# A change to a kernel

A Trainium2 kernel in raw Bass. Each change is traced through the code before it is run; then its result is given, and at the end why.

## The inputs

From the reference program:

~~~python
D_MODEL = 1024
BATCH = 1
SEQ = 256
DEPTH = 2
HEAD_DIM = 64
CHUNK = 64
FOX_HEADS = 4
FOX_BLOCK = 128
GLA_HEADS = 4
GLA_LOWRANK = 16
GLA_TAU = 16.0
RET_HEADS = 4
ROPE_THETA = 10000.0
SSD_HEADS = 8
SSD_GROUPS = 2
SSD_STATE = 64
SSD_CONV = 4
SSD_INNER = SSD_HEADS * HEAD_DIM
SSD_CONV_CH = SSD_INNER + 2 * SSD_GROUPS * SSD_STATE
FOX_W = FOX_HEADS * HEAD_DIM
GLA_W = GLA_HEADS * HEAD_DIM
RET_W = RET_HEADS * HEAD_DIM
N_BRANCH = 4
FFN_HIDDEN = ((8 * D_MODEL + 3 * 256 - 1) // (3 * 256)) * 256
NORM_EPS = 1e-6
IN_SPLITS = (FOX_W, FOX_W, FOX_W, FOX_HEADS,
             GLA_W, GLA_W, GLA_W, GLA_LOWRANK, GLA_W,
             RET_W, RET_W, RET_W, RET_W,
             SSD_INNER, SSD_CONV_CH, SSD_HEADS,
             N_BRANCH * D_MODEL)
N_IN = sum(IN_SPLITS)
N_BRANCHES = 4
BRANCH_WIDTH = D_MODEL // N_BRANCHES
MOBA_HEADS = 4
MOBA_HEAD_DIM = BRANCH_WIDTH // MOBA_HEADS
MOBA_BLOCK = 256
MOBA_TOPK = 3
Q_BLOCK = 128
CONV_WIDTH = 3
DIFF_HEADS = 4
def setup_inputs(seed=0):
    out = dict(first_inputs(seed))
    for name, value in second_inputs(seed + 1).items():
        if name != "x":
            out[name + "_2"] = value
    return out
def setup_inputs(seed=0):
    import zlib
    import numpy as np
    out = dict(_drawn_inputs(seed))
    spreads = {}
    factors = {'fox_qn': 3.825,
     'fox_kn': 5.695,
     'gla_norm': 2.858,
     'ret_norm': 2.851,
     'ssd_conv_b': 3.059,
     'diff_lambda_2': 2.89,
     'ssd_norm': 2.985,
     'diff_subln_g_2': 3.668,
     'pool_scale_2': 2.999,
     'ffn_norm_g_2': 2.861}
    for name, (base, spread) in spreads.items():
        noise = np.random.default_rng([zlib.crc32(name.encode()), seed]).standard_normal(out[name].shape)
        drawn = base * np.exp(spread * noise) if base else spread * noise
        out[name] = jnp.asarray(drawn.astype(out[name].dtype))
    for name, factor in factors.items():
        out[name] = (out[name] * factor).astype(out[name].dtype)
    return out
~~~

## The kernel

This version passes the check below. Parts that the changes do not touch are left out, as marked.

~~~python
import math
from contextlib import ExitStack
import numpy as np
import concourse.bass as bass
from concourse import mybir
F32 = mybir.dt.float32
F32R = mybir.dt.float32r
I32 = mybir.dt.int32
U32 = mybir.dt.uint32
ALU = mybir.AluOpType
ACT = mybir.ActivationFunctionType
AX = mybir.AxisListType.X
P = 128
D = 1024
S = 256
KT = D // P
NT = S // P
# ... lines 18 to 25 left out
FB = 256
RAW = 6
HI = 3
# ... lines 29 to 55 left out
    at = 0
# ... lines 57 to 61 left out
    return np.eye(P, dtype=np.float32)
# ... lines 63 to 78 left out
def parameter_block(v):
# ... lines 80 to 88 left out
    half = lambda m: np.concatenate([twice(m), none(1)], 2)
# ... lines 90 to 99 left out
    at, out = 0, []
# ... lines 101 to 123 left out
def block_chunks(wa, wb, wd):
    J = wa.shape[1] // FB
    both = np.concatenate([wa.reshape(D, J, FB), wb.reshape(D, J, FB)], 2).reshape(D, J * 2 * FB)
# ... lines 127 to 177 left out
def program(nc, a, out, stop=99):
    ctx = ExitStack()
    with ctx:
# ... lines 181 to 185 left out
        top = [base + (-base) % 64]
        def sb(name, shape, dtype=F32, at=None):
            size = int(np.prod(shape[1:])) * 4
            if at is None:
                at = top[0]
                top[0] += size + (-size) % 32
                assert top[0] <= base + room, (name, top[0] - base, room)
            return nc.alloc_sbuf_tensor_at(name, shape, dtype, offset=at)
        ring_at = top[0]
# ... lines 195 to 202 stand in the diff
        g_at = top[0]
        gates = sb("gates", [P, NT, 4096])
        ghi = sb("ghi", [P, 2, NT, P], F32R, at=u_at)
        glo = sb("glo", [P, 2, NT, P], F32R, at=u_at + 2048)
        ghi2 = sb("ghi2", [P, 2, NT, P], F32R, at=u_at + 16384)
# ... lines 208 to 213 stand in the diff
        y = sb("y", [P, D], at=u_at + 11264)
        mhi = sb("mhi", [P, KT, S], F32R, at=u_at + 4096)
        mlo = sb("mlo", [P, KT, S], F32R, at=u_at + 16384 + 4096)
        hrow = sb("hrow", [P, NT, D], at=g_at)
        rope_t = sb("rope_t", [P, 3, NT, 8, 32], at=g_at + 8192)
        sq = sb("sq", [P, NT, 512], at=g_at + 16384)
        fgain = sb("fgain", [P, D], at=g_at + 16384)
        NC = max(v[0] + v[1] for v in CST.values())
        cst = sb("cst", [P, NC])
        def C(name, lo_=0, n=None):
            at, w = CST[name]
            return cst[:, at + lo_:at + (w if n is None else lo_ + n)]
        ident_t = sb("ident_t", [P, P])
# ... lines 227 to 236 left out
        nstat = sb("nstat", [P, 8])
        type1_at = top[0]
        nar_at = top[0]
        wsm = sb("wsm", [P, L1, KT, 28])
        wsm_lo = sb("wsm_lo", [P, L1, KT, 28], F32R, at=nar_at)
# ... lines 242 to 247 left out
        E = sb("E", [P, 6, 256])
# ... lines 249 to 269 left out
        top[0] = type1_at
# ... lines 271 to 284 left out
        top[0] = max(type1_end, type2_end)
        ybT = sb("ybT", [P, 2, S], at=u_at + 4 * 2560)
        plT = sb("plT", [P, 2, S], at=u_at + 4 * 2560 + 2048)
        yrows = [[sb(f"y{i}_{part}", [P, 2, S], F32R, at=at_ + 2048 * (part == "lo")) for part in ("hi", "lo")]
                 for i, at_ in ((1, u_at + 28672), (2, u_at + 12288), (3, kq2_at + 4096))]
# ... lines 290 to 328 left out
        if top[0] > base + room:
            raise ValueError("SBUF")
        bank = [ctx.enter_context(nc.psum_tensor(f"bank{i}", [P, 512], F32)) for i in range(8)]
        X = [4, 5, 6, 7]
# ... lines 333 to 336 left out
        def sem(name):
            return ctx.enter_context(nc.semaphore(name))
        full = [sem(f"bank_full{i}") for i in range(8)]
        free = [sem(f"bank_free{i}") for i in range(8)]
        raw_full = [sem(f"raw_full{i}") for i in range(RAW)]
        hi_ready = sem("hi_ready")
        lo_ready = sem("lo_ready")
        w_used = sem("w_used")
        half_done = sem("half_done")
        up_done = sem("branch_half_done")
        x_loaded, cst_loaded, par_loaded = sem("x_loaded"), sem("cst_loaded"), sem("par_loaded")
        narrow_rounded, narrow_split, glab_loaded = sem("narrow_rounded"), sem("narrow_split"), sem("glab_loaded")
        ident_loaded, bias_loaded = sem("ident_loaded"), sem("bias_loaded")
        par2_loaded, rows_out, bias_in, fgain_in, stored = (sem(n) for n in
            ("par2_loaded", "bias_rows_out", "bias_in", "final_gain_in", "stored"))
        narrow_loaded, tiles_set = sem("narrow_loaded"), sem("constant_tiles_set")
        tri_ready = sem("triangles_ready")
        strips_zeroed = sem("strips_zeroed")
        angles_ready, rot_ready, rates_ready = sem("angles_ready"), sem("rotary_ready"), sem("rates_ready")
        lam_summed, lam_exp = sem("lambda_sums"), sem("lambda_exp")
        first_in = [sem(f"first_weights_in{i}") for i in range(3)]
# ... lines 358 to 363 stand in the diff
        rows_gained = sem("rows_gained")
        pick_ready = sem("pick_ready")
        gather_hi = sem("gather_hi")
        normal_out, slots_zeroed, places_ready, slots_filled = (sem(n) for n in
            ("normal_rows_out", "slots_zeroed", "places_ready", "slots_filled"))
        pulsed = sem("pool_pulsed")
        rows_normal, root_ready = sem("rows_normal"), sem("final_root_ready")
        slot_in, xg_in, y_out, rows_back, x_summed = (sem(n) for n in
            ("slot_in", "gathered_rows_in", "expert_rows_out", "expert_rows_back", "x_summed"))
        moe_gain_in = sem("moe_gain_in")
        dve_link, act_link, pool_link = sem("vector_link"), sem("scalar_link"), sem("pool_link")
# ... lines 375 to 380 left out
        T = {name: sem(name) for name in STEPS}
        def at(name, l, n=1):
            return l * STEPS[name] + n
        uses, fulls = [0] * 8, [0] * 8
        USE, FULL, CH, FFB, HALF = {}, {}, {}, {}, {}
        UPS = {}
        def gbank(n, t, k=None):
            return 2 * ((n + (k is not None and k[0] == "mix2")) % 2) + t
# ... lines 389 to 396 left out
        def branch_of(j):
            n, kt = divmod(j, 10)
# ... lines 399 to 401 left out
        def claim(key, *banks, streamed=False):
            for b in banks:
                uses[b] += 1
                USE[key, b] = uses[b]
                if not streamed:
                    fulls[b] += 1
                    FULL[key, b] = fulls[b]
        phases = []
# ... lines 410 to 414 left out
        phases = phases[:2 * stop]
# ... lines 416 to 418 left out
        for k in phases:
# ... lines 420 to 425 left out
            if k[0] in ("mix1", "mix2"):
# ... lines 427 to 439 left out
                if k[0] == "mix1":
                    for i in range(1, ny):
                        claim((k, "yT", i), X[i % 4])
                    for n in range(2):
                        for br in range(4):
                            claim((k, "up", n, br), *up_banks(k, n, br), streamed=True)
# ... lines 446 to 448 left out
                for i in range(4):
                    claim((k, "mT", i), mbank(k, i))
                claim((k, "out"), 0, 1, 2, 3, streamed=True)
# ... lines 452 to 454 left out
            else:
                J = FFJ[k[0]]
                FFB[k] = ffb
                if k[0] == "moe":
                    claim((k, "logits"), X[0])
                    claim((k, "router"), X[0])
                    claim((k, "rank"), X[1])
                    claim((k, "gather"), 2, 3)
                    u0, f0 = list(uses), list(fulls)
                    for j in range(J):
                        claim((k, "U", j), j % 2, streamed=True)
                        if j == J - 1:
                            claim((k, "next"), 2, 3)
                        claim((k, "T", j), j % 2)
                    claim((k, "D"), X[0], X[1], streamed=True)
                    JU, JF = [m - n for m, n in zip(uses, u0)], [m - n for m, n in zip(fulls, f0)]
                    HALF[k, "last"] = len(HALF) + 1
                    claim((k, "turned"), X[2])
                    for b in (2, 3):
                        uses[b], fulls[b] = uses[b] - 1, fulls[b] - 1
                    claim((k, "scatter"), X[2], X[3], 2, 3)
# ... lines 476 to 484 stand in the diff
                    ffb += 2 * J
                    last_x = [(b, USE[(k, "D"), b] + 1) for b in X]
# ... lines 487 to 492 stand in the diff
            return USE[key, b]
        def ev(key, b):
            return USE[key, b] + 1
        def fl(key, b):
            return FULL[key, b]
        def ybank(k, i):
            return X[i % 4] if k[0] == "mix1" else X[2] if i in (0, 2) else X[3]
        def yrow(k, kt, part):
            if k[0] == "mix2" and kt > 1:
                return yrows[kt // 2 - 1][part][:, kt % 2, :]
            return (xhi, xlo)[part][:, 8 + kt if kt < 2 else kt - 2, :]
        def branch_sem(k, j):
            return (w_used, CH[k] + 32 + j // 4 + 1) if j % 4 == 3 else (up_done, UPS[k, j])
        def strips(a):
            return zs[:, a].rearrange("p t (j s) -> p t s j", s=32)
        def walk(eng, J, u0, tr, u1, dn, middle=None, late=lambda: None):
            u0(0, 0, 0)
            u1(0, 0, 1)
            u0(1, 0, 2)
            tr(0, 0)
            u1(1, 0, 3)
            dn(0, 0, 4)
            n = (J - 3) // 2
            def blocks(first, end):
                with eng.Fori(first, end) as it:
                    for j in (1, 2):
                        u0(j + 1, it, 2 + 3 * j)
                        tr(j, it)
                        u1(j + 1, it, 3 + 3 * j)
                        dn(j, it, 4 + 3 * j)
            if middle is None:
                blocks(0, n)
            else:
                blocks(0, n // 2)
                middle()
                blocks(n // 2, n)
            for j in range(1 + 2 * n, J - 1):
                u0(j + 1, 0, 2 + 3 * j)
                tr(j, 0)
                u1(j + 1, 0, 3 + 3 * j)
                dn(j, 0, 4 + 3 * j)
            late()
            tr(J - 1, 0)
            dn(J - 1, 0, 3 * J - 1)
        def job_walk(eng, J, first, last, u0, tr, u1, dn, behind, late, after=lambda j: None):
# ... lines 538 to 575 left out
        def _(sp):
# ... lines 577 to 582 left out
            def fetch(c, src, e=0, per=0):
                if c >= RAW:
                    sp.wait_ge(w_used, c - RAW + 1 + per * e)
                sp.dma_start(raw[:, c % RAW, :], src).then_inc(raw_full[c % RAW], 16)
# ... lines 587 to 618 left out
        def _(pe):
            mm = nc.tensor.matmul
            ident = ident_t[:, :]
            def tr(dst, src):
                return nc.tensor.transpose(dst, src, ident)
            def gemm_half(banks, c, k0, start, stop, it=0, middle=lambda: None):
                s, h = c % RAW, c % HI
                if c > 0:
                    pe.wait_ge(lo_ready, c + 1 + 6 * it)
                for k in range(4):
                    if c == 0 and k < 3:
                        pe.wait_ge(first_lo, k + 1)
                    elif c == 0:
                        pe.wait_ge(lo_ready, 1)
                    if k == 2:
                        middle()
                    for t in range(NT):
                        tok = slice(t * P, t * P + P)
                        wh, wl = (w[:, i, k * 512:k * 512 + 512] for w, i in ((hi, h), (lo, s)))
                        mm(bank[banks[t]][:, :], xhi[:, k0 + k, tok], wh, start=start and k == 0, stop=False)
                        mm(bank[banks[t]][:, :], xlo[:, k0 + k, tok], wh, start=False, stop=False)
                        last = mm(bank[banks[t]][:, :], xhi[:, k0 + k, tok], wl, start=False, stop=stop and k == 3)
                last.then_inc(w_used, 1)
            def gemm_rows(banks, c, lhs, first, final, it=0, by_half=False, by_columns=False, middle=lambda: None):
                s, h = c % RAW, c % HI
                pe.wait_ge(lo_ready, c + 1 + 6 * it)
                def part(k, t, n):
# ... lines 646 to 680 left out
            def norm(k, tiles):
# ... lines 682 to 689 left out
            def next_norm(k):
                if k in NEXT and NEXT[k][2] != "moe":
                    norm(NEXT[k], (0, 1))
            def rest_of_norm(k):
                key = ("norm", k[1], k[0])
                pe.wait_ge(free[X[1]], ev(key, X[1]))
                if READY[key] is not None:
                    norm(key, (2, 3))
# ... lines 698 to 866 left out
            def strip_scores(k, keys, width, r):
                def part(hs, cols, qs, ks, done):
# ... lines 869 to 951 left out
            def mixer(k):
# ... lines 953 to 958 left out
                def branch_pair(br):
# ... lines 960 to 966 left out
                    for n in range(2):
                        banks = up_banks(k, n, br)
                        for b in banks:
                            pe.wait_ge(free[b], use((k, "up", n, br), b))
# ... lines 971 to 978 left out
                        last.then_inc(up_done if n == 0 else w_used, 1)
                def merged_columns(half):
                    pe.wait_ge(T[name], at(name, l, 2 * half + 2))
                    for i in (2 * half, 2 * half + 1):
                        transposes_to((k, "mT", i), mbank(k, i), [u[:, t, (2 * i + j) * P:(2 * i + j + 1) * P] for j in range(2) for t in range(NT)])
                def branches():
                    c = c0 + 2 * nb
                    for j in range(4 * ny):
                        n, br, kt = branch_of(j)
                        banks, starts, ends = up_banks(k, n, br), j == 0 or branch_end(j - 1), branch_end(j)
                        s, h, o = (c + j // 4) % RAW, (c + j // 4) % HI, j % 4 * 512
                        if j % 4 == 0:
                            pe.wait_ge(lo_ready, c + j // 4 + 1)
                        if starts:
                            for b in banks:
                                pe.wait_ge(free[b], use((k, "up", n, br), b))
                        if n == 0 and kt % 2 == 0:
                            pe.wait_ge(free[ybank(k, kt // 2)], ev((k, "yT", kt // 2), ybank(k, kt // 2)))
# ... lines 997 to 1002 left out
                        if j % 4 == 3:
                            last.then_inc(w_used, 1)
                        elif ends:
                            last.then_inc(up_done, 1)
                        if ends and (n, br) == (1, 2):
                            merged_columns(0)
                pe.wait_ge(free[X[0]], ev(("norm", l, k[0]), X[0]))
                for pos in range(2 * nb):
                    n, half = divmod(pos, 2)
                    banks = [gbank(n, t, k) for t in range(NT)]
                    if half == 0:
                        for b in banks:
                            pe.wait_ge(free[b], use((k, "gemm", n), b))
                    gemm_half(banks, c0 + pos_step(k, pos), 4 * half, half == 0, half == 1,
                              middle=(lambda: rest_of_norm(k)) if pos == 0 else (lambda: merged_columns(0)) if not first and pos == 25 else lambda: None)
                    if pos == 0:
                        for i in (2, 3):
                            pe.wait_ge(free[X[i]], ev(("norm", l, k[0]), X[i]))
                        if k == phases[1]:
                            pe.wait_ge(cst_loaded, 16)
                    if pos == 1 and k == phases[1]:
                        b = X[3]
                        pe.wait_ge(bias_loaded, 16 * 3)
                        pe.wait_ge(free[b], use("bias_rows", b))
                        mm(bank[b][0:8, 0:384], tab[0:33, :], onehot[0:33, :], start=True, stop=True).then_inc(full[b], 1)
# ... lines 1028 to 1043 left out
                for b in range(4) if first else range(2):
                    pe.wait_ge(free[b], use((k, "out"), b))
                def other_columns():
                    for b in (2, 3):
                        pe.wait_ge(free[b], use((k, "out"), b))
                for i in range(4):
                    pe.wait_ge(free[mbank(k, i)], ev((k, "mT", i), mbank(k, i)))
                    gemm_rows((0, 1, 2, 3), c, lambda kk, t: (mhi[:, 2 * i + kk, t * P:t * P + P], mlo[:, 2 * i + kk, t * P:t * P + P]),
                              i == 0, i == 3, by_half=i == 3, by_columns=i == 0 and not first,
                              middle=(lambda: next_norm(k)) if i == 3 else (lambda: merged_columns(1)) if i == 1
                              else other_columns if i == 0 and not first else lambda: None)
                    c += 1
            def feed_forward(k, J):
                c0 = CH[k]
                def up(j, it, c, half):
# ... lines 1059 to 1090 stand in the diff
                for i in range(2):
                    b = 2 + i
                    pe.wait_ge(free[b], use((k, "gather"), b))
                    for m in range(4):
                        for t in range(NT):
                            last = mm(bank[b][:, m * P:m * P + P], hrow[:, t, (4 * i + m) * P:(4 * i + m + 1) * P],
                                      pick[:, t, :], start=t == 0, stop=t == NT - 1)
                    last.then_inc(full[b], 1)
            def scatter(k, J, nj):
                last = nj - 1
                def turned():
                    b = X[2]
                    pe.wait_ge(pick_ready, 2)
                    pe.wait_ge(free[b], use((k, "turned"), b))
                    for t in range(NT):
                        done = tr(bank[b][:, t * P:t * P + P], pick_g[:, t, :])
                    done.then_inc(full[b], 1)
                down_rows(k, J, J - 1, 0, 0, nj, between=turned, by_half=True)
                for b, (t, n) in zip((X[2], X[3], 2, 3), ((0, 0), (0, 1), (1, 0), (1, 1))):
                    pe.wait_ge(free[b], use((k, "scatter"), b) + JU[b] * last)
                    pe.wait_ge(free[X[n]], ev((k, "D"), X[n]) + JU[X[n]] * last)
                    mm(bank[b][:, :], pick_t[:, t, :], y[:, n * 512:n * 512 + 512], start=True, stop=True).then_inc(full[b], 1)
            def down_rows(k, J, j, it, o, e, job=None, between=lambda: None, by_half=False):
# ... lines 1114 to 1116 left out
                s, h = c % RAW, c % HI
                pe.wait_ge(lo_ready, c + 1 + 6 * it + 3 * J * e)
                def part(m, n):
                    dst, first, final = bank[X[n]][:, :], j == 0 and m == 0, j == J - 1 and m == 1
# ... lines 1121 to 1131 left out
                last.then_inc(w_used, 1)
            def expert_job(k, J, e, first, last):
                c0, per = CH[k] - 1, 3 * J
                def up(j, it, c, half):
                    b = j % 2
                    if half == 0:
                        pe.wait_ge(free[b], use((k, "U", j), b) + 2 * it + JU[b] * e)
                    if j == 0:
                        pe.wait_ge(free[2 + half], ev((k, "gather"), 2 + half) + JU[2 + half] * e)
                    s, h = (c0 + c) % RAW, (c0 + c) % HI
                    pe.wait_ge(lo_ready, c0 + c + 1 + 6 * it + per * e)
                    for m in range(4):
                        kt, w = 4 * half + m, slice(m * 512, m * 512 + 512)
                        mm(bank[b][:, :], xhi[:, kt, 0:P], hi[:, h, w], start=kt == 0, stop=False)
                        mm(bank[b][:, :], xlo[:, kt, 0:P], hi[:, h, w], start=False, stop=False)
                        last = mm(bank[b][:, :], xhi[:, kt, 0:P], lo[:, s, w], start=False, stop=kt == KT - 1)
                    last.then_inc(w_used, 1)
                def next_rows():
                    pe.wait_ge(xg_in, 16 * e + 16)
                    for i in range(2):
                        b = 2 + i
                        pe.wait_ge(free[b], use((k, "next"), b) + JU[b] * e)
                        for m in range(4):
                            last = tr(bank[b][:, m * P:m * P + P], xg[:, (4 * i + m) * P:(4 * i + m + 1) * P])
                        last.then_inc(full[b], 1)
                def turn(j, it):
                    b = j % 2
                    if last and j == J - 1:
                        return
                    turn_block(j, it)
                def turn_block(j, it):
                    b = j % 2
                    pe.wait_ge(free[b], use((k, "T", j), b) + 2 * it + JU[b] * e)
                    tr(bank[b][:, 0:P], gprod[:, 0, 0:P])
                    tr(bank[b][:, P:2 * P], gprod[:, 0, P:2 * P]).then_inc(full[b], 1)
                def down(j, it, c):
                    if j == 0:
                        for b in (X[0], X[1]):
                            pe.wait_ge(free[b], use((k, "D"), b) + JU[b] * e)
# ... lines 1171 to 1210 left out
        def _(act):
# ... lines 1212 to 1216 left out
            def go(dst, src, f, **kw):
                return nc.scalar.activation(dst, src, f, **kw)
            def conv(c, it=0, eo=0, per=0):
                if c >= END and not per:
                    return
                act.wait_ge(raw_full[c % RAW], 16 * (c // RAW + 1) + 16 * it + 16 * (per // RAW) * eo)
                if c >= HI:
                    act.wait_ge(w_used, c - HI + 1 + 6 * it + per * eo)
                go(hi[:, c % HI, :], raw[:, c % RAW, :], ACT.Copy).then_inc(hi_ready, 1)
# ... lines 1226 to 1236 left out
            def norm(k, n, ready):
# ... lines 1238 to 1246 left out
                def scale():
# ... lines 1248 to 1265 left out
                for i in range(4):
                    b = X[i]
                    act.wait_ge(full[b], fl(k, b))
                    for j in range(2):
                        kt = 2 * i + j
# ... lines 1271 to 1299 left out
            def gemm_out(k, n):
# ... lines 1301 to 1303 left out
                for t in range(NT):
# ... lines 1305 to 1307 left out
                    else:
                        o = (n - mixb) * 512
                        evac((k, "gemm", n), b, gates[:, t, o:o + 512], bank[b][:, :], ACT.Tanh,
                             scale=nstat[:, 6 + t:7 + t])
            def wait_full(key, b):
                act.wait_ge(full[b], fl(key, b))
# ... lines 1314 to 1418 left out
            def work2(k, pos):
# ... lines 1420 to 1422 left out
                if pos in (2, 10):
                    key = (k, "aqk" if pos == 2 else "dqk")
                    for i, scale in ((0, 1.0), (2, 0.125 if pos == 2 else 32 ** -0.5)):
                        b = X[1 if i == 0 else 0]
                        wait_full(key, b)
                        go(kq2[:, i].rearrange("p a b -> p (a b)"), bank[b][:, :], ACT.Copy, scale=scale).then_inc(T["kq2_hi"], 1)
# ... lines 1429 to 1453 left out
            def round_y(k, i):
# ... lines 1455 to 1461 left out
                for j in range(2):
                    kt = 2 * i + j
# ... lines 1464 to 1466 left out
            def round_merged(k, half):
                for i in (2 * half, 2 * half + 1):
                    b = mbank(k, i)
                    wait_full((k, "mT", i), b)
                    go(mhi[:, 2 * i:2 * i + 2, :], bank[b][:, :].rearrange("p (j t) -> p j t", j=2), ACT.Copy,
                       scale=0.5).then_inc(T["m_hi" if k[0] == "mix1" else "m_hi_b"], 1)
            def mixer(k):
# ... lines 1474 to 1476 left out
                for pos in range(2 * nb):
                    if pos > 0 or k == phases[1]:
                        conv(c0 + pos_step(k, pos) + 2)
# ... lines 1480 to 1482 left out
                    if k == phases[1] and pos == 10:
                        rotation()
                    if k == phases[1] and pos == 17:
# ... lines 1486 to 1490 left out
                    if not first and pos in UP_AT:
                        conv(c0 + up_step(UP_AT[pos]) + 2)
                c = c0 + 2 * nb
                if first:
                    for i in range(1, ny):
                        round_y(k, i)
                    for j in range(4 * ny):
                        if j % 4 == 0:
                            conv(c + j // 4 + 2)
                        if branch_end(j) and branch_of(j)[0:2] == (1, 2):
                            round_merged(k, 0)
                c += ny
                for i in range(4):
                    conv(c + i + 2)
                    if i == 1:
                        round_merged(k, 1)
            def feed_forward(k, J):
# ... lines 1508 to 1521 stand in the diff
                    b = 2 + i
                    act.wait_ge(full[b], fl((k, "gather"), b) + JF[b] * e)
                    go(xhi[:, 4 * i:4 * i + 4, 0:P], bank[b][:, :].rearrange("p (m n) -> p m n", m=4), ACT.Copy).then_inc(gather_hi, 1)
            def rows_done(k, J, o, e, by_half=False, halves=(0, 1)):
                for n in halves:
                    if by_half and n == 0:
                        act.wait_ge(half_done, HALF[k, "last"])
                    else:
                        act.wait_ge(w_used, CH[k] - 1 + o + 1 + 3 * J * e)
                    go(y[:, n * 512:n * 512 + 512], bank[X[n]][:, :], ACT.Copy).then_inc(free[X[n]], 1)
            def expert_job(k, J, e, first, last):
                c0, per = CH[k] - 1, 3 * J
                def down(j, it, c):
                    if not (last and j == J - 2):
                        conv(c0 + c + 2, it, e, per)
                def up_done(j, it, c):
                    conv(c0 + c + 2, it, e, per)
                    if j == 0 and not first:
                        rows_done(k, J, 1, e, halves=(0,))
                    act.wait_ge(w_used, c0 + c + 1 + 6 * it + per * e)
                    go(silu[:, 0, :], bank[j % 2][:, 0:FB], ACT.Silu).then_inc(silu_done, 1)
                def turn(j, it):
                    b = j % 2
                    act.wait_ge(full[b], fl((k, "T", j), b) + it + JF[b] * e)
                    go(ghi[:, :, j % 2, :], bank[b][:, 0:FB].rearrange("p (a b) -> p a b", a=2), ACT.Copy).then_inc(ghi_done, 1)
                    if j == 0 and not first:
                        rows_done(k, J, 1, e, halves=(1,))
                job_walk(act, J, first, last, lambda j, it, c: conv(c0 + c + 2, it, e, per), turn, up_done, down, lambda: None, lambda: gathered(k, e + 1))
# ... lines 1550 to 1558 left out
            act.dma_start(ident_t[:, :], a["ident"]).then_inc(ident_loaded, 16)
# ... lines 1560 to 1563 left out
            for k, ready in zip(phases, XREADY):
# ... lines 1565 to 1571 left out
                else:
                    def normalised(t):
                        act.wait_ge(rows_gained, t + 1)
                        go(hnorm[:, t, :], hrow[:, t, :], ACT.Copy, scale=nstat[:, 4 + t:5 + t]).then_inc(rows_normal, 1)
# ... lines 1576 to 1583 left out
                    for t in range(NT):
# ... lines 1585 to 1587 left out
                        go(nstat[:, 4 + t:5 + t], nstat[:, t:t + 1], ACT.Sqrt, scale=1.0 / D, bias=eps1).then_inc(root_ready, 1)
# ... lines 1589 to 1591 left out
        def _(dve):
# ... lines 1593 to 1598 left out
            def conv(c, it=0, eo=0, per=0):
                if c >= END and not per:
                    return
                dve.wait_ge(hi_ready, c + 1 + 6 * it + per * eo)
                V.tensor_tensor(lo[:, c % RAW, :], raw[:, c % RAW, :], hi[:, c % HI, :].bitcast(F32),
                                ALU.subtract).then_inc(lo_ready, 1)
            def conv_first(i):
# ... lines 1606 to 1610 left out
                V.tensor_tensor(lo[:, 0, w], raw[:, 0, w], hi[:, 0, w].bitcast(F32), ALU.subtract).then_inc(first_lo if i < 3 else lo_ready, 1)
            def lo_tiles(b, hi_sem, hi_val, i, gain, row=lambda kt, part: (xhi, xlo)[part][:, kt, :]):
                dve.wait_ge(hi_sem, hi_val)
                for j in range(2):
                    kt = 2 * i + j
# ... lines 1616 to 1620 left out
            def add_to_x(k, n):
                if k[0] in ("mix1", "mix2"):
                    banks, key, end = (0, 1, 2, 3), (k, "out"), CH[k] + (32 + 5 if k[0] == "mix1" else 26 + 4) + 4
                else:
                    banks, key, end = X, (k, "D"), CH[k] + 3 * FFJ[k[0]]
# ... lines 1626 to 1632 left out
            def norm(k, n, before=None):
# ... lines 1634 to 1674 left out
            def wait_full(key, b):
                dve.wait_ge(full[b], fl(key, b))
# ... lines 1677 to 1718 left out
            def convolve(k, i):
# ... lines 1720 to 1727 left out
                for sh in (1, 2, 3):
                    for j in range(2):
                        dst = E[:, 2 * i + j, sh:S]
# ... lines 1731 to 1742 left out
            def split_kq(k, key, n, i, b, scale=None):
                dve.wait_ge(T["kq_hi"], at("kq_hi", k[1], n))
                h, src = kq[:, i].rearrange("p a b -> p (a b)").bitcast(F32), bank[b][:, :]
                dst = kq[:, i + 1].rearrange("p a b -> p (a b)")
# ... lines 1747 to 1891 left out
            def work2(k, pos):
# ... lines 1893 to 1916 left out
                elif pos == 6:
# ... lines 1918 to 1923 left out
                    for sh in (1, 2):
                        for j in range(2):
                            dst = ybT[:, j, sh:S]
# ... lines 1927 to 1988 left out
            def mixer(k):
# ... lines 1990 to 1993 left out
                name, added = ("whole", "merged") if first else ("whole_b", "merged_b")
                def shares(n, br):
                    out_of(k, mixb + 2 * br + n)
                    for t in range(NT):
                        b = up_banks(k, n, br)[t]
                        gg = gates[:, t, br * 1024 + n * 512:br * 1024 + n * 512 + 512]
                        dst = u[:, t, n * 512:n * 512 + 512] if br == 0 else gg
                        V.scalar_tensor_tensor(out=dst, in0=gg, scalar=1.0, in1=bank[b][:, :], op0=ALU.add, op1=ALU.mult).then_inc(free[b], 1)
                def last_sums(n):
                    dve.wait_ge(T[added], at(added, l, 4 * n + 4 if first else 2 * n + 6))
                    for t in range(NT):
                        b = up_banks(k, n, 3)[t]
                        dve.wait_ge(free[b], ev((k, "up", n, 3), b))
                        m = u[:, t, n * 512:n * 512 + 512]
                        V.tensor_tensor(m, m, gates[:, t, 3072 + n * 512:3072 + n * 512 + 512], ALU.add).then_inc(T[name], 1)
                def split_merged(half):
                    for i in (2 * half, 2 * half + 1):
                        b, done = mbank(k, i), "m_hi" if first else "m_hi_b"
                        dve.wait_ge(T[done], at(done, l, i + 1))
                        V.scalar_tensor_tensor(out=mlo[:, 2 * i:2 * i + 2, :], in0=bank[b][:, :].rearrange("p (j t) -> p j t", j=2), scalar=0.5,
                                               in1=mhi[:, 2 * i:2 * i + 2, :].bitcast(F32), op0=ALU.mult, op1=ALU.subtract).then_inc(free[b], 1)
                for pos in range(2 * nb):
# ... lines 2016 to 2033 left out
                    if not first and pos in UP_AT:
                        br = UP_AT[pos]
                        conv(c0 + up_step(br) + 2)
                        dve.wait_ge(up_done, UPS[k, br])
# ... lines 2038 to 2040 left out
                        else:
                            dve.wait_ge(w_used, c0 + up_step(br) + 1)
                            shares(1, br)
                    if not first and pos == 25:
                        split_merged(0)
                        dve.wait_ge(w_used, c0 + up_step(3) + 1)
# ... lines 2047 to 2049 left out
                if first:
                    for i in range(1, ny):
                        split_y(k, i)
                    for j in range(4 * ny):
                        if j % 4 == 0:
                            conv(c0 + pos + j // 4 + 2)
# ... lines 2056 to 2063 left out
                for i in range(4):
                    if i < 3:
                        conv(c0 + pos + ny + i + 2)
                    if first and i == 0:
                        last_sums(1)
                    if i == 1:
                        split_merged(1)
            def feed_forward(k, J):
                c0, f0 = CH[k], FFB[k]
                def down(j, it, c):
# ... lines 2074 to 2093 stand in the diff
                last.then_inc(pick_ready, 1)
            def pick_last(k, e):
                b = X[2]
                for t in range(NT):
                    last = V.tensor_scalar(pick_g[:, t, :], C("slots"), jobpos[:, t, bass.ds(e, 1)], jobgate[:, t, bass.ds(e, 1)],
                                           ALU.is_equal, ALU.mult)
                last.then_inc(pick_ready, 1)
                wait_full((k, "turned"), b)
                V.tensor_copy(pick_t[:, :, :].rearrange("p t n -> p (t n)"), bank[b][:, 0:NT * P]).then_inc(free[b], 1)
            def gathered(k, e, halves=(0, 1)):
                for i in halves:
                    b, rows = 2 + i, slice(4 * i, 4 * i + 4)
                    dve.wait_ge(gather_hi, 2 * e + i + 1)
                    V.tensor_tensor(xlo[:, rows, 0:P], bank[b][:, :].rearrange("p (m n) -> p m n", m=4),
                                    xhi[:, rows, 0:P].bitcast(F32), ALU.subtract).then_inc(free[b], 1)
            def scattered(k, e):
                dve.wait_ge(x_summed, 4 * NT)
                for b, (t, n) in zip((X[2], X[3], 2, 3), ((0, 0), (0, 1), (1, 0), (1, 1))):
                    xx = x[:, t, n * 512:n * 512 + 512]
                    dve.wait_ge(full[b], fl((k, "scatter"), b) + JF[b] * e)
                    V.tensor_tensor(xx, bank[b][:, :], xx, ALU.add).then_inc(free[b], 1)
            def returned(p):
                t, i, n = p // 4, p // 2 % 2, slice(p % 2 * 512, p % 2 * 512 + 512)
# ... lines 2117 to 2121 left out
            def expert_job(k, J, e, first, last):
                c0, per, f0 = CH[k] - 1, 3 * J, FFB[k]
                def down(j, it, c):
# ... lines 2125 to 2134 left out
                def up_done(j, it, c):
# ... lines 2136 to 2142 left out
                    dve.wait_ge(silu_done, f0 + j + 1 + 2 * it + J * e)
                    V.tensor_tensor(gprod[:, 0, :], bank[j % 2][:, FB:2 * FB], silu[:, 0, :], ALU.mult).then_inc(free[j % 2], 1)
                    if last and j == J - 1:
                        V.tensor_tensor(*halves[1], ALU.subtract).then_inc(lo_ready, 1)
                def turn(j, it):
                    dve.wait_ge(ghi_done, f0 + j + 1 + 2 * it + J * e)
                    V.tensor_tensor(glo[:, :, j % 2, :], bank[j % 2][:, 0:FB].rearrange("p (a b) -> p a b", a=2),
                                    ghi[:, :, j % 2, :].bitcast(F32), ALU.subtract).then_inc(free[j % 2], 1)
                job_walk(dve, J, first, last, lambda j, it, c: conv(c0 + c + 2, it, e, per), turn, up_done, down,
                         lambda: return_tables() if first else None, lambda: gathered(k, e + 1), after)
            def route(k):
# ... lines 2154 to 2174 left out
                dve.wait_ge(norm_rstd, len([p for p in phases if p[0] == "norm"]))
                link(V.tensor_tensor(top2[:, :, 1:2], m8[:, :, 1:2], m8[:, :, 0:1], ALU.subtract))
                V.tensor_tensor(top2[:, :, 1:2], top2[:, :, 1:2], nstat[:, 4:6].unsqueeze(2), ALU.mult).then_inc(route_m, 1)
# ... lines 2178 to 2249 left out
            def angles():
# ... lines 2251 to 2255 left out
                A, Kt_, R = ang[:, 0], ang[:, 2], ang[:, 3]
# ... lines 2257 to 2271 left out
                    last = V.tensor_scalar(lam[:, l, 3:4], C("ones", 0, 1), LAM_INIT[l], None, ALU.mult)
# ... lines 2273 to 2443 left out
FFJ = {"ffn1": FH1 // FB, "ffn2": FH1 // FB, "moe": FH2 // FB}
# ... lines 2445 to 2477 left out
~~~

## The check

Each version is built for the chip and then run in the instruction-level simulator with its race detector on. The run must end, and the outputs must be finite and agree with the reference within bounds. A version can fail by a data race, a semaphore race, a deadlock, NaN or inf, wrong values, a read of memory that it has not written, or a refusal by the build. The simulator fills memory that was never written with NaN and refuses most reads of bytes that still belong to an earlier tile.

## Change 1, to the kernel above

~~~diff
--- before.py
+++ after.py
@@ -195,8 +195,10 @@
         raw = sb("raw", [P, RAW, 2048])
         lo = sb("w_lo", [P, RAW, 2048], F32R, at=ring_at)
         hi = sb("w_hi", [P, HI, 2048], F32R)
+        x_at = top[0]
         xhi = sb("xhi", [P, 10, S], F32R)
         xlo = sb("xlo", [P, 10, S], F32R)
+        xboth = sb("xboth", [P, 2, 10, S], F32R, at=x_at)
         x = sb("x", [P, NT, D])
         u_at = top[0]
         u = sb("u", [P, NT, 4096])
@@ -208,6 +210,9 @@
         glo2 = sb("glo2", [P, 2, NT, P], F32R, at=u_at + 16384 + 2048)
         silu = sb("silu", [P, NT, FB], at=u_at + 4096)
         gprod = sb("gprod", [P, NT, FB], at=u_at + 6144)
+        diag = sb("diag", [P, NT, P], at=u_at + 8192)
+        rstd_row = sb("rstd_row", [P, S], at=u_at + 9216)
+        side = sb("side", [P, 4, S], at=u_at + 10240)
         pick = sb("pick", [P, NT, P], at=u_at + 8192)
         pick_g = sb("pick_g", [P, NT, P], at=u_at + 9216)
         pick_t = sb("pick_t", [P, NT, P], at=u_at + 10240)
@@ -358,6 +363,9 @@
         first_hi, first_lo = sem("first_weights_hi"), sem("first_weights_lo")
         norm_rstd, norm_h, norm_hi = sem("norm_rstd"), sem("norm_rows"), sem("norm_hi")
         silu_done, ghi_done = sem("silu_done"), sem("gated_hi")
+        first_block_done, side_ready, gate_scaled, product_ready, glo_done = (sem(n) for n in
+            ("first_channels_done", "remainder_products_out", "gate_scaled", "gated_product_ready", "gated_lo"))
+        diag_ready = sem("rstd_diagonal_ready")
         route_m, route_e = sem("route_max"), sem("route_exp")
         chosen_ready, routed = sem("chosen_ready"), sem("routed")
         router_rounded, router_split = sem("router_rounded"), sem("router_split")
@@ -476,9 +484,8 @@
                     c += 2
                 else:
                     for j in range(J):
-                        for t in range(NT):
-                            claim((k, "U", j), 2 * (j % 2) + t, streamed=True)
-                            claim((k, "T", j), 2 * (j % 2) + t)
+                        claim((k, "U", j), 0, 1, 2, 3, streamed=True)
+                    claim((k, "R"), X[3])
                     claim((k, "D"), *X, streamed=True)
                     HALF[k, "D"] = len(HALF) + 1
                     c += 3 * J
@@ -487,6 +494,8 @@
         END = c
         READY = dict(zip(phases, XREADY))
         NEXT = dict(zip(phases, phases[1:]))
+        NORMS = {p: i for i, p in enumerate(p for p in phases if p[0] == "norm")}
+        DENSE = {p: i for i, p in enumerate(p for p in phases if p[0] in ("ffn1", "ffn2"))}
         def gated(j):
             return (ghi2, glo2) if j % 2 else (ghi, glo)
         def use(key, b):
@@ -1059,32 +1068,49 @@
                     if j == 0:
                         for i in (2, 3) if half else (0,):
                             pe.wait_ge(free[X[i]], ev(("norm", k[1], k[0]), X[i]))
-                    banks = [gbank(j, t) for t in range(NT)]
-                    if half == 0:
-                        for b in banks:
-                            pe.wait_ge(free[b], use((k, "U", j), b) + 2 * it)
-                    gemm_half(banks, c0 + c, 4 * half, half == 0, half == 1, it,
-                              middle=(lambda: rest_of_norm(k)) if j == 0 and half == 0 else lambda: None)
-                def turn(j, it):
-                    if j < J - 1:
-                        turn_block(j, it)
-                def turn_block(j, it):
-                    for t in range(NT):
-                        b = gbank(j, t)
-                        pe.wait_ge(free[b], use((k, "T", j), b) + 2 * it)
-                        tr(bank[b][:, 0:P], gprod[:, t, 0:P])
-                        tr(bank[b][:, P:2 * P], gprod[:, t, P:2 * P]).then_inc(full[b], 1)
+                    s, h = (c0 + c) % RAW, (c0 + c) % HI
+                    pe.wait_ge(lo_ready, c0 + c + 1 + 6 * it)
+                    def channels(m, kk):
+                        kt, w = 4 * half + kk, slice(kk * 512 + (m % 2) * FB + m // 2 * P, kk * 512 + (m % 2) * FB + m // 2 * P + P)
+                        both = bank[m][:, :].rearrange("p (a b) -> p a b", a=2)
+                        if kt < KT - 1:
+                            mm(both, hi[:, h, w], xboth[:, :, kt, :], start=kt == 0, stop=False)
+                            return mm(bank[m][:, 0:S], lo[:, s, w], xhi[:, kt, :], start=False, stop=False)
+                        mm(bank[m][:, 0:S], lo[:, s, w], xhi[:, kt, :], start=False, stop=False)
+                        return mm(both, hi[:, h, w], xboth[:, :, kt, :], start=False, stop=True)
+                    if j == 0 and half == 0:
+                        for m in range(4):
+                            pe.wait_ge(free[m], use((k, "U", j), m))
+                        for kk in range(4):
+                            if kk == 2:
+                                rest_of_norm(k)
+                            for m in range(4):
+                                last = channels(m, kk)
+                    else:
+                        for m in range(4):
+                            if half == 0:
+                                pe.wait_ge(free[m], use((k, "U", j), m) + 2 * it)
+                            for kk in range(4):
+                                last = channels(m, kk)
+                            if half == 1 and m == 1:
+                                last.then_inc(first_block_done, 1)
+                    last.then_inc(w_used, 1)
+                    if j == 0 and half == 1:
+                        b = X[3]
+                        pe.wait_ge(free[b], use((k, "R"), b))
+                        pe.wait_ge(diag_ready, DENSE[k] + 1)
+                        for t in range(NT):
+                            last = mm(bank[b][:, t * P:t * P + P], C("ones"), diag[:, t, :], start=True, stop=True)
+                        last.then_inc(full[b], 1)
                 def down(j, it, c):
                     if j == 0:
                         for b in X:
                             pe.wait_ge(free[b], use((k, "D"), b))
-                    for t in range(NT):
-                        b = gbank(j, t)
-                        pe.wait_ge(free[b], ev((k, "T", j), b) + 2 * it)
+                    pe.wait_ge(glo_done, FFB[k] + 2 * j + 2 + 4 * it)
                     gh, gl = gated(j)
                     gemm_rows(X, c0 + c, lambda kk, t: (gh[:, kk, t, :], gl[:, kk, t, :]), j == 0, j == J - 1, it, by_half=j == J - 1,
-                              middle=lambda: turn_block(J - 1, 0) if j == J - 2 else next_norm(k) if j == J - 1 else None)
-                walk(pe, J, lambda j, it, c: up(j, it, c, 0), turn, lambda j, it, c: up(j, it, c, 1), down)
+                              middle=(lambda: next_norm(k)) if j == J - 1 else lambda: None)
+                walk(pe, J, lambda j, it, c: up(j, it, c, 0), lambda j, it: None, lambda j, it, c: up(j, it, c, 1), down)
             def gather(k):
                 pe.wait_ge(rows_gained, NT)
                 pe.wait_ge(pick_ready, 1)
@@ -1508,14 +1534,26 @@
                 c0 = CH[k]
                 def up_done(j, it, c):
                     conv(c0 + c + 2, it)
-                    for t in range(NT):
-                        act.wait_ge(w_used, c0 + c + 1 + 6 * it)
-                        go(silu[:, t, :], bank[gbank(j, t)][:, 0:FB], ACT.Silu, scale=nstat[:, 4 + t:5 + t]).then_inc(silu_done, 1)
+                    for m in range(2):
+                        if m == 0:
+                            act.wait_ge(first_block_done, FFB[k] // 2 + j + 1 + 2 * it)
+                        else:
+                            act.wait_ge(w_used, c0 + c + 1 + 6 * it)
+                        for i in (2 * m, 2 * m + 1):
+                            last = go(side[:, i, :], bank[i][:, S:2 * S], ACT.Copy)
+                        last.then_inc(side_ready, 1)
+                    for m in range(2):
+                        act.wait_ge(gate_scaled, FFB[k] + 2 * j + m + 1 + 4 * it)
+                        go(silu[:, m, :], silu[:, m, :], ACT.Silu).then_inc(silu_done, 1)
+                    if j == J - 1:
+                        rounded(j, it)
+                def rounded(j, it):
+                    for m in range(2):
+                        act.wait_ge(product_ready, FFB[k] + 2 * j + m + 1 + 4 * it)
+                        go(gated(j)[0][:, m, :, :].rearrange("p t n -> p (t n)"), gprod[:, m, :], ACT.Copy).then_inc(ghi_done, 1)
                 def turn(j, it):
-                    for t in range(NT):
-                        b = gbank(j, t)
-                        act.wait_ge(full[b], fl((k, "T", j), b) + it)
-                        go(gated(j)[0][:, :, t, :], bank[b][:, 0:FB].rearrange("p (a b) -> p a b", a=2), ACT.Copy).then_inc(ghi_done, 1)
+                    if j < J - 1:
+                        rounded(j, it)
                 walk(act, J, lambda j, it, c: conv(c0 + c + 2, it) if c else None, turn, up_done, lambda j, it, c: conv(c0 + c + 2, it))
             def gathered(k, e):
                 for i in range(2):
@@ -2074,20 +2112,48 @@
                     if j < J - 1:
                         conv(c0 + c + 2, it)
                 def up_done(j, it, c):
+                    def added(m):
+                        dve.wait_ge(side_ready, f0 + 2 * j + m + 1 + 4 * it)
+                        for i, dst in ((2 * m, silu), (2 * m + 1, gprod)):
+                            V.tensor_tensor(dst[:, m, :], bank[i][:, 0:S], side[:, i, :], ALU.add).then_inc(free[i], 1)
+                    def scaled(m):
+                        for i, dst in ((2 * m + 1, gprod), (2 * m, silu)):
+                            dve.wait_ge(free[i], ev((k, "U", j), i) + 2 * it)
+                            last = V.tensor_tensor(dst[:, m, :], dst[:, m, :], rstd_row[:, :], ALU.mult)
+                        last.then_inc(gate_scaled, 1)
                     conv(c0 + c + 2, it)
-                    for t in range(NT):
-                        b = gbank(j, t)
-                        dve.wait_ge(silu_done, f0 + 2 * j + t + 1 + 4 * it)
-                        V.scalar_tensor_tensor(out=gprod[:, t, :], in0=bank[b][:, FB:2 * FB], scalar=nstat[:, 4 + t:5 + t],
-                                               in1=silu[:, t, :], op0=ALU.mult, op1=ALU.mult).then_inc(free[b], 1)
+                    added(0)
+                    if j > 0:
+                        scaled(0)
+                    added(1)
+                    if j == 0:
+                        b = X[3]
+                        wait_full((k, "R"), b)
+                        V.tensor_copy(rstd_row[:, :], bank[b][:, 0:S]).then_inc(free[b], 1)
+                        dve.wait_ge(free[b], ev((k, "R"), b))
+                        scaled(0)
+                    scaled(1)
+                    if j == J - 1:
+                        products(j, it)
+                def products(j, it):
+                    for m in range(2):
+                        dve.wait_ge(silu_done, f0 + 2 * j + m + 1 + 4 * it)
+                        V.tensor_tensor(gprod[:, m, :], gprod[:, m, :], silu[:, m, :], ALU.mult).then_inc(product_ready, 1)
+                    for m in range(2):
+                        dve.wait_ge(ghi_done, f0 + 2 * j + m + 1 + 4 * it)
+                        gh, gl = (part[:, m, :, :].rearrange("p t n -> p (t n)") for part in gated(j))
+                        V.tensor_tensor(gl, gprod[:, m, :], gh.bitcast(F32), ALU.subtract).then_inc(glo_done, 1)
                 def turn(j, it):
-                    for t in range(NT):
-                        b = gbank(j, t)
-                        dve.wait_ge(ghi_done, f0 + 2 * j + t + 1 + 4 * it)
-                        gh, gl = gated(j)
-                        V.tensor_tensor(gl[:, :, t, :], bank[b][:, 0:FB].rearrange("p (a b) -> p a b", a=2),
-                                        gh[:, :, t, :].bitcast(F32), ALU.subtract).then_inc(free[b], 1)
-                walk(dve, J, lambda j, it, c: conv(c0 + c + 2, it), turn, up_done, down)
+                    if j < J - 1:
+                        products(j, it)
+                def up_begun(j, it, c):
+                    conv(c0 + c + 2, it)
+                    if j == 0:
+                        dve.wait_ge(norm_rstd, NORMS["norm", k[1], k[0]] + 1)
+                        for t in range(NT):
+                            last = V.tensor_scalar(diag[:, t, :], ident_t[:, :], nstat[:, 4 + t:5 + t], None, ALU.mult)
+                        last.then_inc(diag_ready, 1)
+                walk(dve, J, up_begun, turn, up_done, down)
             def pick_first():
                 for t in range(NT):
                     last = V.tensor_scalar(pick[:, t, :], C("slots"), jobpos[:, t, 0:1], nstat[:, 4 + t:5 + t], ALU.is_equal, ALU.mult)
~~~

### Trace

1. Hunks, in order.
- H1: `xboth` [P,2,10,S] F32R aliases `xhi` and `xlo` at `x_at`.
- H2: `diag`, `rstd_row`, `side` at `u_at` + 8192, 9216, 10240.
- H3: six new semaphores.
- H4: dense claims become U on banks 0-3 per j and R on `X[3]`; the T claims go.
- H5: `NORMS`, `DENSE`.
- H6: PE `up` makes the weights stationary, adds the R matmul, drops `turn`; `down` waits on `glo_done`.
- H7: ACT copies the upper bank halves to `side`, runs Silu in place, adds `rounded`.
- H8: DVE `added`, `scaled`, `products`, `diag`.

2. Layout. `xhi` is 10·256·4 = 10240 bytes, a multiple of 32, so `xlo` starts at `x_at`+10240 and `xboth[:,1]` is `xlo`. `diag` covers 8192-9216, `rstd_row` 9216-10240, `side` 10240-14336. They miss `ghi`/`glo` (0-4096), `silu` (4096), `gprod` (6144-8192) and `ghi2` (16384). They overlap `pick*`, `y`, `mhi`, `ybT` and `yrows[1]`, all of other phases. `top` does not grow.

3. Is `diag` written while `mhi` (4096-12288) is still read? PE's out `gemm_rows` read `mhi` up to the mixer's last chunk. DVE's `up_begun` runs `conv(c0+2)` first, which waits on `hi_ready`; ACT's `conv` of that chunk waits `w_used >= c0+2-3+1 = c0`, the completion of the mixer's last chunk. That chain closes it. The `nstat[:,4+t]` read sits behind the `norm_rstd` wait; `route` uses the same one-per-norm count.

4. Semaphore count. Six more. The size of `STEPS` is left out, so no total can be formed.

5. Shared counts. `silu_done` and `ghi_done` still rise 2 per j, matching `ffb += 2 * J`, so the expert waits on `f0` keep their meaning. `side_ready`, `gate_scaled`, `product_ready`, `glo_done` rise only in dense phases, 2 per j, and use the same base. That base is exact while no moe phase precedes a dense one; the phase list is left out. FFN_HIDDEN = 2816, J = 11, n = 4. `first_block_done` rises once per j: j=0 waits 1; j=1, it=0 waits 2; j=10 waits 11; second layer base 22//2 = 11.

6. Banks 0-3. Each U claim adds one use; `added` gives one `free[i]` increment per j. In the loop u0(j+1, it) runs j=2,3 with `+ 2 * it`: block 2+2·it has use(2)+2·it. After the loop `range(9, 10)` gives u0(10, 0), with use(10). Consistent. Removed with `turn`: the waits on `ev(T)` in `down`, replaced by `glo_done >= FFB+2j+2+4·it`, which is 2 for j=0 and 22 for j=10.

7. Bank `X[3]`. Norm use n, R use n+1, D use n+2. PE waits `free >= use(R)` = `ev(norm)`, met by the norm's release; the DVE copy to `rstd_row` adds one, meeting D's wait. `last_x` derives from `USE[D]`. `full[X[3]]` gains one claim and one increment. The R matmuls are two single `start=True, stop=True` groups on disjoint columns; the second clears only bits. ones^T·diag puts rstd of token t·128+n in every row, the wanted broadcast.

8. Accumulation. At kt=0 the `both` matmul starts and writes all 512 columns of bank m; the `lo` matmul adds on 0:256. Each m has its own bank, so interleaving at j=0 opens no two groups in one bank. Columns: m=0 gate 0:128, m=1 up 256:384, m=2 gate 128:256, m=3 up 384:512. `gh[:, kk, t, :]` as stationary is then channels by tokens. The operands are F32R on both sides, N = 512 or 256; the R matmul is fp32 on both sides.

9. At j=0, half 0, `xboth` rows 0,1 need `free[X[0]]` at `ev(norm)`, waited; rows 2,3 follow `rest_of_norm`, which waits on `X[1]`; half 1 waits on `X[2]`, `X[3]`. Writers use the names `xhi`/`xlo` over the same bytes, which are written before these reads.

10. Do ACT and DVE meet in one bank? ACT reads `bank[0]`, `bank[1]` after `first_block_done`, while PE writes, of banks 0-3, only banks 2, 3. `side_ready` rides on the second copy only. The Trainium skill, "PSUM — Partial Sum Buffer", states ScalarE and VectorE queues are strict FIFO and that increments fire on completion; the first copy is earlier on the same datapath. DVE `added(0)` then reads banks 0, 1 while ACT reads 2, 3; `added(1)` waits for the second `side_ready`. PE's next start waits on `free[m]`. No pair shares a bank.

11. Reuse of `side`. ACT rewrites `side[0:2]` at j+1 after `first_block_done`, which follows PE's waits on `free[0]`, `free[1]` from `added(0)` of j. `side[2:4]` follows `w_used`, behind `free[2]`, `free[3]`. Closed through PE.

12. Same-engine reads on DVE. The Trainium skill, "VectorE: DVE Perf Modes", warns that a read after a write on DVE needs a semaphore. `scaled` waits `free[i] >= ev(U)` before each in-place multiply; `rstd_row` has `dve.wait_ge(free[b], ev((k, "R"), b))`. `products` reads `gprod[m]` after `silu_done`, which follows `gate_scaled`, carried by the instruction behind the `gprod` scaling. The `gl` subtraction follows `ghi_done`, itself behind `product_ready`.

13. Reuse of `silu`, `gprod`. DVE order: `up_done(j)`, then u0(j+1), `products(j)`, `added(j+1)`. At the start: u1(0), u0(1), tr(0), u1(1). `added(j+1)` overwrites `silu[m]`, `gprod[m]` after DVE waited on `silu_done` and `ghi_done` of j, so ACT's accesses are complete. Against DVE's own `gl` reads, `added(j+1)` waits on `side_ready`; that increment does not descend from `glo_done`, so this write after read rests on the in-order DVE queue, with `conv` in between.

14. Reuse of `gated(j)`. `rounded(j)` overwrites what `down(j-2)` read. For j=2: `down(0)` is chunk 4; ACT's u0(3), c=8, runs `conv(10)` with `w_used >= 8`. Closed. For j=10, `rounded` sits in u1(10), c=30: `conv(32)` waits `w_used >= 30`, and `down(8)` is chunk 28. `gl` follows through `ghi_done`.

15. Deadlock. PE: u0(j+1) needs `added(j)`, which needs only u1(j). ACT tr(j) needs `product_ready(j)`; DVE reaches it after its u0(j+1) `conv`, fed by ACT's earlier `conv`. ACT's u1 `conv(c+2)` needs `w_used >= c`, PE's u0, free of later work. At j=0, DVE waits on R before `scaled(0)`; R needs `diag_ready`, given earlier. For j=10, DVE runs `products(10)` before dn(9)'s `conv(33)`; ACT's `rounded(10)` precedes its own `conv(33)`, and PE's `down(9)` needs `lo_ready` for chunk 31, already given. No cycle.

16. Weighing. No count disagrees, no bank is shared unguarded, and no cycle appears. The riskiest new access is ACT's read of `bank[0]`, `bank[1]` in mid-chunk, closed by `act.wait_ge(first_block_done, ...)` and `dve.wait_ge(side_ready, ...)`. The remaining risks are the queue-ordered overwrite in step 13, the increments carried by the last instruction only, and the semaphore total. The forecast is a pass.

Verdict before the run: it passes the check (chance of passing: 70 in 100).

### Result

The version read memory that it had not written, or went out of bounds.

~~~text
RuntimeError: Attempt to read data for sbuf tensor xboth_54 (id: 12) accessed memory that's potentially conflicting with
  - xhi_52 (line 193, 
~~~

## Trying a fix

The message, cut after "line 193,", says that a read through `xboth_54` met bytes held by `xhi_52`. Hunk H1 allocates `xhi`, `xlo` and then `xboth` at `x_at`, so three tensors name the same bytes. Norm code fills them through `xhi` and `xlo`; no printed line writes `xboth`. The first dense `mm(both, hi[:, h, w], xboth[:, :, kt, :], ...)` therefore reads bytes that still belong to another tensor. Step 9 saw the two names but took earlier writing as enough. The added `xboth = sb(...)` set this off. A repair must give writers and readers one tensor. Making `xhi` and `xlo` views of `xboth` does so at the allocation, for every user, and keeps the joined operand. The other new aliases, `diag`, `rstd_row` and `side`, are written and read under their own names.

~~~diff
--- before.py
+++ after.py
@@ -196,8 +196,7 @@
         lo = sb("w_lo", [P, RAW, 2048], F32R, at=ring_at)
         hi = sb("w_hi", [P, HI, 2048], F32R)
-        x_at = top[0]
-        xhi = sb("xhi", [P, 10, S], F32R)
-        xlo = sb("xlo", [P, 10, S], F32R)
-        xboth = sb("xboth", [P, 2, 10, S], F32R, at=x_at)
+        xboth = sb("xboth", [P, 2, 10, S], F32R)
+        xhi = xboth[:, 0, :, :]
+        xlo = xboth[:, 1, :, :]
         x = sb("x", [P, NT, D])
         u_at = top[0]
~~~

Every write and read of these bytes now goes through `xboth`, so the ownership conflict goes. The size stays 2·10240 = 20480 bytes and no later offset moves; no wait or count changes. The new risk is that a left-out line may use `xhi` or `xlo` in a way that a view does not allow. The refused read also hid everything after the first dense matmul, including the queue-ordered overwrite of step 13. A pass is likelier than not. Chance of passing: 80 in 100.

The patched version failed with a data race.

~~~text
RaceCondition: Single-core race (core 0)
WRITE(gprod_61) without proper synchronization with prior op READ(gprod_61) which is DVE instruction #317, but this WRITE is only synchronized with DVE instructions through #316.
Prior Instruction I-13629 : DVE TensorTensor wait:S[gated_hi]>=1 out=[dt.float32r@glo_57_set:[[512, 128], [1, 256]]] in=[dt.float32@gprod_61_set:[[512, 128], [1, 256]], dt.float32@ghi_56_set:[[512, 128], [1, 256]]] op=AluOpType.subtract  update:S[gated_lo]++1
Current Instruction I-13636 : DVE TensorTensor out=[dt.float32@gprod_61_set:[[512, 128], [1, 256]]] in=[dt.float32@bank1_set:[[512, 128], [1, 256]], dt.float32@side_64_set+256:[[1024, 128], [1, 256]]] op=AluOpType.add  update:S[bank_free1]++1
~~~

### A second try, on top of the first

The first fault is gone: no read of `xboth` is refused, and a second fault that it hid now shows. The message names the subtraction in `products` for j = 0, m = 0, DVE #317, as a reader of `gprod`; #13636 is the `gprod` write of `added(0)` for j = 1. The latest count that DVE awaited, `ghi_done`, reaches its own work only through `product_ready`, hence through #316. `side_ready` descends from PE and ACT work that does not wait on `glo_done` of j = 0. Step 13 left this to queue order, which the detector does not accept. A repair can wait on the subtraction's own increment before `added(0)`. After j-1 the count is f0 + 2·(j-1) + 2 + 4·it = f0 + 2·j + 4·it, and it covers both halves.

~~~diff
--- before.py
+++ after.py
@@ -2122,4 +2122,6 @@
                         last.then_inc(gate_scaled, 1)
                     conv(c0 + c + 2, it)
+                    if j > 0:
+                        dve.wait_ge(glo_done, f0 + 2 * j + 4 * it)
                     added(0)
                     if j > 0:
~~~

DVE issued both subtractions of j-1 before this wait, so it cannot block on later work, and both `gprod` writes now follow the reads. The counts run 2, 4, 6 and, in the loop, rise by 4 per pass. The reads of `silu` by `products` were already covered through `ghi_done`. The run stopped at the first dense block, so later phases and a base `FFB[k]` that rests on left-out lines remain the risk; a pass is likely. Chance of passing: 82 in 100.

The patched version passed the check.

The run confirms both patches together, though not on a chip; the view patch alone ended in the race. The wait cures the `gprod` fault. No run shows whether a chip would have overwritten `gprod` before the subtraction had read it. The wait covers more than `added(0)` needs: it also covers half 1's subtraction, whose `gprod` operand `added(1)`, not `added(0)`, overwrites. The last cause calls `ghi_done` "the latest count that DVE awaited"; `conv` awaits `hi_ready` and `added` awaits `side_ready` after it.

## Why change 1 failed

The first rule comes from the check: most reads of bytes that still belong to another tensor are refused. Before the change these rows were written and read as `xhi` and `xlo`. By the code a chip would read the right bytes behind the `free[X[i]]` waits, so only the checker objects (not run on a chip). The second rule comes from the race report: an overwrite needs synchronization with an earlier read, even between two DVE instructions.

The trace in hindsight. Step 9 stood on the first fault and closed it with "which are written before these reads", taking a write under one name to make the bytes readable under another. Step 2 verified the offsets of `xboth`, correctly, but not ownership; its list of overlaps also left out `u`, which starts at `u_at` and spans `diag`, `rstd_row` and `side`, and `plT`, which lies at `u_at` + 12288 under `side`.

Step 13 found the second fault: it saw that `side_ready` does not descend from `glo_done`, and let queue order stand for a wait. The second run flagged that overwrite; the patched version closes it with `dve.wait_ge(glo_done, f0 + 2 * j + 4 * it)`. Step 16 listed it among the remaining risks, but ranked the copies from `bank[0]` and `bank[1]` as riskiest, and neither run's message concerns those.

The counts in steps 5, 6, 14 and 15 recount correctly for J = 11, which the trace took from FFN_HIDDEN; the value of `FH1` in `FFJ` is left out.

To carry over. When a change declares a new SBUF tensor with `at=` over existing tensors, look for a write under the new name before its first read. If there is none, matching offsets do not help: the simulator refuses most such reads. Where DVE overwrites what its own earlier compute instruction read, look for a wait that descends from that read or an explicit drain between the two; the race detector does not accept queue order alone there.
